# A change to a kernel

A Trainium2 kernel in Tile for eight cores. Each change is traced through the code before it is run; then its result is given, and at the end why.

## The inputs

From the reference program:

~~~python
D_MODEL = 1024
BATCH = 1
SEQ = 1024
DEPTH = 1
D_CONV = D_MODEL // 2
CONV_WIDTH = 31
M_INNER = D_MODEL // 2
M_HEADS = 4
M_HEAD_DIM = M_INNER // M_HEADS
QK_CONV_WIDTH = 4
CHUNK = 64
N_GROUPS = 4
E_PER_GROUP = 8
N_EXPERTS = N_GROUPS * E_PER_GROUP
TOP_K = 2
D_EXPERT = D_MODEL // 2
EXPERT_ROWS = 128
RMS_EPS = 1e-6
LN_EPS = 1e-5
IN_WIDTHS = (D_CONV, D_CONV, M_INNER, M_INNER, M_INNER, M_INNER, M_HEADS, M_HEADS, D_MODEL, D_MODEL)
D_IN = 2 * D_CONV + 4 * M_INNER + 2 * M_HEADS + 2 * D_MODEL
kernel_name = "hybrid_conformer_mlstm_hmoe_adaln"
_drawn_inputs = setup_float32
def setup_float32(seed: int = 0) -> dict:
    key = jax.random.key(0)
    ks = jax.random.split(key, 32)
    L, D = DEPTH, D_MODEL
    def nrm(k, shape, scale):
        return jax.random.normal(k, shape, jnp.float32) * scale
    b_if = jnp.concatenate([
        nrm(ks[6], (L, M_HEADS), 0.1),
        jnp.linspace(3.0, 6.0, M_HEADS, dtype=jnp.float32)[None, :] + nrm(ks[7], (L, M_HEADS), 0.1)], axis=-1)
    return {
        "x": nrm(ks[0], (BATCH, SEQ, D), 1.0),
        "c": nrm(ks[1], (BATCH, D), 1.0),
        "w_ada": nrm(ks[2], (L, D, 6 * D), 0.5 * D ** -0.5),
        "b_ada": nrm(ks[3], (L, 6 * D), 0.02),
        "g_norm1": 1.0 + nrm(ks[4], (L, D), 0.02),
        "w_in": nrm(ks[5], (L, D, D_IN), D ** -0.5),
        "b_if": b_if,
        "conv_dw_w": nrm(ks[8], (L, CONV_WIDTH, D_CONV), CONV_WIDTH ** -0.5),
        "conv_dw_b": nrm(ks[9], (L, D_CONV), 0.02),
        "conv_ln_g": 1.0 + nrm(ks[10], (L, D_CONV), 0.02),
        "conv_ln_b": nrm(ks[11], (L, D_CONV), 0.02),
        "w_conv_out": nrm(ks[12], (L, D_CONV, D), D_CONV ** -0.5),
        "qk_conv_w": nrm(ks[13], (L, QK_CONV_WIDTH, 2 * M_INNER), QK_CONV_WIDTH ** -0.5),
        "qk_conv_b": nrm(ks[14], (L, 2 * M_INNER), 0.02),
        "m_norm_g": 1.0 + nrm(ks[15], (L, M_INNER), 0.02),
        "w_m_out": nrm(ks[16], (L, M_INNER, D), M_INNER ** -0.5),
        "w_out": nrm(ks[17], (L, D, D), D ** -0.5),
        "g_norm2": 1.0 + nrm(ks[18], (L, D), 0.02),
        "w_rg": nrm(ks[19], (L, D, N_GROUPS), D ** -0.5),
        "b_rg": nrm(ks[20], (L, N_GROUPS), 0.01),
        "w_re": nrm(ks[21], (L, D, N_EXPERTS), D ** -0.5),
        "b_re": nrm(ks[22], (L, N_EXPERTS), 0.01),
        "w_e_gate": nrm(ks[23], (L, N_EXPERTS, D, D_EXPERT), D ** -0.5),
        "w_e_up": nrm(ks[24], (L, N_EXPERTS, D, D_EXPERT), D ** -0.5),
        "w_e_down": nrm(ks[25], (L, N_EXPERTS, D_EXPERT, D), D_EXPERT ** -0.5),
        "g_final": 1.0 + nrm(ks[26], (D,), 0.02),
    }
def setup_float32(seed=0):
    import zlib
    import numpy as np
    out = dict(_drawn_inputs(seed))
    spreads = {}
    factors = {'b_ada': 2.913,
     'g_norm1': 8.0,
     'conv_dw_b': 8.0,
     'conv_ln_g': 8.0,
     'conv_ln_b': 8.0,
     'qk_conv_b': 8.0,
     'm_norm_g': 8.0,
     'g_norm2': 5.55,
     'b_rg': 8.0,
     'b_re': 8.0,
     'g_final': 2.8}
    for name, (base, spread) in spreads.items():
        noise = np.random.default_rng([zlib.crc32(name.encode()), seed]).standard_normal(out[name].shape)
        drawn = base * np.exp(spread * noise) if base else spread * noise
        out[name] = __import__('jax').numpy.asarray(drawn.astype(out[name].dtype))
    for name, factor in factors.items():
        out[name] = (out[name] * factor).astype(out[name].dtype)
    return out
def setup_inputs():
    return {k: jnp.asarray(v).astype(jnp.bfloat16) for k, v in setup_float32(0).items()}
~~~

## The kernel

This version passes the check below. Parts that the changes do not touch are left out, as marked.

~~~python
import numpy as np
import concourse.bass as bass
from concourse import mybir
from concourse.libnrt import get_dma_mask_from_physical, logical_to_physical_core_id, PhysicalAddress
RG = [list(range(8))]
NEG = -1.0e30
def input_shard_spec():
    return {}
def _const_table():
    t = np.zeros((128, 384), np.float32)
    p = np.arange(128)
    t[:, 0:128] = np.eye(128)
    t[:, 128:256] = (p[:, None] <= p[None, :])
    t[:, 256:384] = (p[:, None] < p[None, :])
    return t
def _core_table():
    t = np.zeros((8, 128, 784), np.float32)
    p = np.arange(128)
    for c in range(8):
        par, head = c & 1, c >> 1
        t[c, :, 0] = (1 - par) * 128.0 ** -0.5
        t[c, :, 1] = par * 128.0 ** -0.5
# ... lines 23 to 32 left out
def kernel(tc, ins, outs):
# ... lines 34 to 36 left out
    AF, OP, AX = mybir.ActivationFunctionType, mybir.AluOpType, mybir.AxisListType
    V, S, G, T = nc.vector, nc.scalar, nc.gpsimd, nc.tensor
# ... lines 39 to 44 left out
    def bcast(ap, n):
        return ap.unsqueeze(len(ap.shape)).to_broadcast(list(ap.shape) + [n])
    def exch(o, i, pat, kind, **kw):
        with tc.collective(replica_groups=RG, shared_outs=[o], sems=1) as cc:
            (r,) = cc.sems
            inc = cc.remote_dma_broadcast_einops(o, i, remote_sem=r, **{kind: pat}, **kw)
            return cc.wait_inc(r, inc, acquire=[o])
    with (
        tc.sbuf_pool(name="keep", bufs=1) as K,
        tc.psum_pool(name="ps", bufs=8) as PS,
        tc.tile_pool(name="dr", bufs=1, space=bass.MemoryType.DRAM) as DR,
    ):
        def ps(shape, dt, name):
            return PS.tile(shape, dt, name=name, tag="b")
        def warm(src, n, behind=None):
            pw_ = ps([128, 512], f32, "pw_")
            for _ in range(n):
                i = T.matmul(pw_[:], idb[:], src, start=True, stop=True)
                if behind is not None:
                    follow(i, behind)
        F_ = tc.sbuf_pool(name="pf", bufs=1, side="right")
        PF = F_.__enter__()
        A = tc.sbuf_pool(name="pa", bufs=1)
        PA = A.__enter__()
        X_ = tc.sbuf_pool(name="px", bufs=1)
        PX = X_.__enter__()
        pidg = nc.gpsimd.partition_id()
        headg = (pidg >> 1).with_bounds(min_val=0, max_val=3)
        rowsA = PA.tile([64, 128], bf, name="rowsA")
        rowsB = PA.tile([64, 128], bf, name="rowsB")
        V.memset(rowsB[:], 0.0)
        def ld(dst, src, eng=None):
            return (eng or nc.sync).dma_start(out=dst, in_=src)
        r128 = lambda ap: ap.rearrange("(k p) -> k p", p=128)
        ct = K.tile([128, 384], f32, name="ct")
        wsrc = ins["w_ada"][0].rearrange("(k p) c -> p k c", p=128)
        wada1 = PX.tile([128, 8, 256], bf, name="wada1")
# ... lines 82 to 84 left out
        wr = PX.tile([128, 8, 840], bf, name="wr")
        wada2 = PX.tile([128, 8, 512], bf, name="wada2")
        def ldw(o, n, c0, eng):
            return ld(wr[:, :, o:o + n], w_in[0][:, ds(c0, n)].rearrange("(k p) c -> p k c", p=128), eng)
        pts = K.tile([128, 12], f32, name="pts")
# ... lines 90 to 97 left out
        for j in range(8):
            xt = PX.tile([128, 1024], bf, name="xt", bufs=7)
# ... lines 100 to 114 left out
        ldw(128, 128, 1536 + head * 128, nc.sync)
        late = ld(wada2[:], wsrc[:, :, ds(pid * 512 + 2048, 512)])
        pt = PA.tile([128, 784], f32, name="pt")
        ld(pt[:, 12:784], ptab[:, :, 12:784][ds(pid, 1)].rearrange("o p f -> (o p) f"))
        dww = PA.tile([128, 64], bf, name="dww")
        V.memset(dww[:], 0.0)
        ld(dww[0:31, :], ins["conv_dw_w"][0][:, ds(pid * 64, 64)])
        bdw = PA.tile([128, 64], bf, name="bdw")
        V.memset(bdw[:], 0.0)
        ld(bdw[0:1, :], ins["conv_dw_b"][0].rearrange("(o c) -> o c", o=1)[:, ds(pid * 64, 64)])
        bif8 = PA.tile([128, 8], bf, name="bif8")
        ld(bif8[:], ins["b_if"][0:1, :].to_broadcast([128, 8]))
        brt = PA.tile([128, 36], bf, name="brt")
        ld(brt[:, 0:4], ins["b_rg"][0:1, :].to_broadcast([128, 4]))
        ld(brt[:, 4:36], ins["b_re"][0:1, :].to_broadcast([128, 32]))
        xo = K.tile([128, 1024], bf, name="xo")
        ld(xo[:], x[0][ds(pid * 128, 128), :])
        wrt_b = PA.tile([128, 8, 36], bf, name="wrt_b")
# ... lines 133 to 135 left out
        def load_expert(pool, e, offs=None):
            out, dmas = [], []
            for q, (nm, key, kt, n) in enumerate((("wg", "w_e_gate", 8, 512), ("wu", "w_e_up", 8, 512), ("wd", "w_e_down", 4, 1024))):
                kw = {} if offs is None else {"offset": offs + 8192 * q}
                t = pool.tile([128, kt, n], bf, name=f"{nm}{e}", **kw)
                src = ins[key][0][ds(pid + 8 * e, 1)].rearrange("o (k p) f -> p (o k) f", p=128)
                for h in range(2):
                    sl = slice(h * kt // 2, (h + 1) * kt // 2)
                    dmas.append((t[:, sl, :], src[:, sl, :]))
                out.append(t)
            wts.append(out)
            return dmas
        def fill(pieces, behind=None):
            ds_ = [ld(*p) for p in pieces]
            if behind is not None:
                after(ds_, behind)
        def after(insts, name):
            for q in insts:
                tc.add_manual_dep(q.ins, name.ins.name, mybir.DependencyInfo(mybir.DependencyClass.Sync, mybir.DependencyReason.DATA), reason="order of loads")
        def follow(i, o):
            tc.add_manual_dep(i.ins, o.ins.name, mybir.DependencyInfo(mybir.DependencyClass.NoSync, mybir.DependencyReason.DATA), reason="order on the engine")
        wout = PF.tile([128, 8, 1024], fr, name="wout", offset=0)
        wo_src = ins["w_out"][0].rearrange("(k p) c -> p k c", p=128)
        ybufs = [DR.tile([1024, 512], bf, name=f"ybuf{h}") for h in range(2)]
        zt = PA.tile([128, 256], bf, name="zt")
# ... lines 161 to 164 left out
        idb = K.tile([128, 128], bf, name="idb")
        V.tensor_copy(idb[:], idf)
        nhf = K.tile([128, 8], f32, name="nhf")
        V.memset(nhf[:], -0.5)
        def rsq(out, ms, n=1):
            return G.tensor_tensor(out, ms, nhf[:, 0:n], op=OP.pow)
        cols = K.tile([128, 128], f32, name="cols")
        prc = ps([128, 8], bf, "prc")
        T.transpose(prc[:], rowsA[0:8, :], idb[0:8, 0:8])
        cc8 = PA.tile([128, 8], f32, name="cc8")
        V.tensor_copy(cc8[:], prc[:])
        sc = PA.tile([128, 8], f32, name="sc")
        th = PA.tile([128, 8], f32, name="th")
# ... lines 178 to 180 left out
        cs = PA.tile([128, 8, 2], f16, name="cs")
        V.tensor_copy(cs[:, :, 0], sc[:])
        V.tensor_tensor(cs[:, :, 1], sc[:], cs[:, :, 0], op=OP.subtract)
        def matvec(w, n, name):
            pm = ps([128, n, 2], f32, "pm" + name)
            for m in range(n):
                for k in range(8):
                    T.matmul(pm[:, m, :], w[:, k, 128 * m:128 * m + 128], cs[:, k, :], start=k == 0, stop=k == 7)
            snd = K.tile([128, n], f32, name="ms" + name)
            mt = PA.tile([128, n, 2], f32, name="mt" + name)
            V.tensor_copy(mt[:], pm[:])
            snd_i = V.tensor_tensor(snd[:], mt[:, :, 0], mt[:, :, 1], op=OP.add)
            if name == "1":
                after(xld, snd_i)
            rcv = K.tile([128, 8, n], f32, name="mr" + name)
            return rcv, exch(rcv[:], snd[:], "R p f -> S p R f", "repeat")
        mr1, mwait = matvec(wada1, 2, "1")
        pr = ps([128, 64], bf, "pr")
        T.transpose(pr[:], rowsA[:], idb[0:64, 0:64])
        V.tensor_copy(cols[:, 0:64], pr[:])
        warm(wada1[:, 0:2, :], 10)
        ss = PA.tile([128, 8], f32, name="ss")
        rstd = PA.tile([128, 8], f32, name="rstd")
        junk = PX.tile([128, 1024], bf, name="junk")
        xT = PX.tile([128, 8, 1024], fr, name="xT")
        xord, sq0, vts = [], [], []
        def x_tile(j):
            px = ps([128, 8, 128], bf, "px")
            for k in range(8):
                T.transpose(px[:, k, :], xts[j][:, 128 * k:128 * k + 128], idb[:])
            i = (V.tensor_copy if j > 1 else S.copy)(xT[:, :, 128 * j:128 * j + 128], px[:])
            xord.append(i)
            if j > 1:
                follow(i, scaled)
            i = S.activation(junk[:], xts[j][:], AF.Square, accum_out=ss[:, j:j + 1])
            if j:
                follow(i, xord[1])
            else:
                sq0.append(i)
        def rstd_half(h, behind=None):
            c = slice(4 * h, 4 * h + 4)
            i = G.tensor_scalar(rstd[:, c], ss[:, c], 1.0 / 1024, 1e-6, op0=OP.mult, op1=OP.add)
            if behind is not None:
                follow(i, behind)
            tc.add_manual_dep(i.ins, mwait.ins.name, mybir.DependencyInfo(mybir.DependencyClass.NoSync, mybir.DependencyReason.DATA), reason="after the exchange")
            return rsq(rstd[:, c], rstd[:, c], 4)
        rbc = PX.tile([128, 1024], f32, name="rbc")
        def rbc_half(h):
            p1 = ps([128, 512], f32, "p1")
            for j4 in range(4):
                j = 4 * h + j4
                T.matmul(p1[:, 128 * j4:128 * j4 + 128], rstd[:, j:j + 1].to_broadcast([128, 128]), idf, start=True, stop=True)
            S.copy(rbc[:, 512 * h:512 * h + 512], p1[:])
        mod = K.tile([128, 48], f32, name="mod")
        V.tensor_tensor(mod[:, 0:16], mr1[:].rearrange("p r f -> p (r f)"), cols[:, 16:32], op=OP.add)
        a1 = K.tile([128, 8], f32, name="a1")
        V.scalar_tensor_tensor(a1[:], mod[:, 8:16], 1.0, cols[:, 8:16], op0=OP.add, op1=OP.mult)
        sh16 = K.tile([128, 8], f16, name="sh16")
        V.tensor_copy(sh16[:], mod[:, 0:8])
        wc = PX.tile([128, 8, 384], fr, name="wc")
        wt = PX.tile([128, 8, 452], fr, name="wt")
        for k in range(8):
            scaled = V.tensor_scalar(wt[:, k, 0:448], wr[:, k, 384:832], a1[:, k:k + 1], None, op0=OP.mult)
        ifm = PA.tile([128, 8, 2, 4], f32, name="ifm")
        V.tensor_tensor(ifm[:], wr[:, :, 832:840].rearrange("p k (a b) -> p k a b", a=2),
                        pts[:, 4:12].rearrange("p (a b) -> p a b", a=2).unsqueeze(1).to_broadcast([128, 8, 2, 4]), op=OP.mult)
        ifs = PA.tile([128, 8, 2], f32, name="ifs")
        V.tensor_reduce(ifs[:], ifm[:], axis=AX.X, op=OP.add)
        ifb = PA.tile([128, 8, 2], bf, name="ifb")
        V.tensor_copy(ifb[:], ifs[:])
        V.tensor_tensor(ifs[:], ifs[:], bcast(a1[:], 2), op=OP.mult)
        V.tensor_copy(wt[:, :, 448:450], ifs[:])
        V.tensor_tensor(wt[:, :, 450:452], ifs[:], wt[:, :, 448:450].bitcast(f32), op=OP.subtract)
        sht = PX.tile([128, 452], f32, name="sht")
        vt = PA.tile([128, 8, 130], fr, name="vt")
        cst = PA.tile([128, 2], f32, name="cst")
        V.memset(cst[:, 0:1], 1.0)
        V.memset(cst[:, 1:2], 0.0)
        V.tensor_copy(vt[:, :, 128:130], cst[:].unsqueeze(1).to_broadcast([128, 8, 2]))
        gsend = PA.tile([128, 8, 320], f16, name="gsend")
        ift = PA.tile([128, 8, 4], f32, name="ift")
        def setup_columns():
            prb = ps([128, 64], bf, "prb")
            T.transpose(prb[:], rowsB[:], idb[0:64, 0:64])
            V.tensor_copy(cols[:, 64:128], prb[:])
            psh = ps([128, 4], f32, "psh")
            for g in range(3):
                for k in range(8):
                    T.matmul(psh[:, g:g + 1], wr[:, k, 128 * g:128 * g + 128], sh16[:, k:k + 1], start=k == 0, stop=k == 7)
            shc = PA.tile([128, 4], f32, name="shc")
            V.tensor_copy(shc[:, 0:3], psh[:, 0:3])
            V.tensor_scalar(shc[:, 3:4], shc[:, 2:3], 0.5, None, op0=OP.mult)
            nsh = PA.tile([128, 2], f32, name="nsh")
            V.tensor_scalar(nsh[:], shc[:, 0:2], -1.0, None, op0=OP.mult)
            qkb = PA.tile([128, 2], f32, name="qkb")
            V.tensor_reduce(qkb[:], cols[:, 78:86].rearrange("p (g w) -> p g w", g=2), axis=AX.X, op=OP.add)
            V.tensor_tensor(qkb[:], qkb[:], shc[:, 0:2], op=OP.mult)
            V.tensor_tensor(qkb[:], qkb[:], cols[:, 76:78], op=OP.add)
            pw = ps([128, 32], f32, "pw")
            dw2 = PA.tile([32, 128], bf, name="dw2")
            i = V.tensor_copy(dw2[:].rearrange("p (d c) -> p d c", d=2), dww[0:32, :].unsqueeze(1).to_broadcast([32, 2, 64]))
            follow(i, xord[7])
            T.matmul(pw[:], dw2[:], idb[0:32, 0:32], start=True, stop=True)
            wl = PA.tile([128, 32], f32, name="wl")
            V.tensor_scalar(wl[:], pw[:], 0.5, None, op0=OP.mult)
            wp = PA.tile([128, 16], f32, name="wp")
            V.memset(wp[:], 0.0)
            V.tensor_copy(wp[0:64, :], wl[0:64, 0:32:2])
            V.tensor_copy(wp[64:128, 1:16], wl[64:128, 1:31:2])
            D = PA.tile([128, 16, 64], f16, name="D")
            G.tensor_tensor(D[0:64], idf[0:64, 0:64].unsqueeze(1).to_broadcast([64, 16, 64]), bcast(wp[0:64, :], 64), op=OP.mult)
            G.tensor_tensor(D[64:128], idf[64:128, 64:128].unsqueeze(1).to_broadcast([64, 16, 64]), bcast(wp[64:128, :], 64), op=OP.mult)
            dqs = []
            for g in range(2):
                dq = PA.tile([128, 4, 128], f16, name=f"dq{g}")
                G.tensor_tensor(dq[:], idf.unsqueeze(1).to_broadcast([128, 4, 128]), bcast(cols[:, 78 + 4 * g:82 + 4 * g], 128), op=OP.mult)
                dqs.append(dq)
            return dict(shc=shc, nsh=nsh, qkb=qkb, D=D, dqs=dqs)
        x_tile(0)
        x_tile(1)
        follow(sq0[0], xord[1])
        pt_ = ps([128, 450], f32, "pt_")
        for k in range(8):
            l = sh16[:, k:k + 1].to_broadcast([128, 128])
            T.matmul(pt_[:, 0:448], l, wr[:, k, 384:832], start=k == 0, stop=k == 7)
        for k in range(8):
            l = sh16[:, k:k + 1].to_broadcast([128, 128])
            T.matmul(pt_[:, 448:450], l, ifb[:, k, :], start=k == 0, stop=k == 7)
        V.tensor_copy(sht[:, 0:450], pt_[:])
        V.memset(sht[:, 450:452], 0.0)
        x_tile(2)
        for j in range(8):
            if j < 5:
                x_tile(j + 3)
            if j == 0:
                p0i = rstd_half(0)
            if j == 4:
                p1i = rstd_half(1, p0i)
                for k in range(8):
                    i = ld(wout[:, k, :], wo_src[:, k, :], nc.gpsimd)
                    after([i], late)
                    follow(i, p1i)
            if j >= 2 and j % 2 == 0:
                for k in range((j - 2) // 2 * 3, min(8, (j - 2) // 2 * 3 + 3)):
                    follow(S.activation(wc[:, k, :], wr[:, k, 0:384], AF.Copy, scale=a1[:, k:k + 1]), vts[j - 2])
            if j == 5:
                sc_ = setup_columns()
            if j >= 6:
                rbc_half(j - 6)
            pz = ps([128, 452], f32, "pzt")
            for k in range(8):
                T.matmul(pz[:], xT[:, k, 128 * j:128 * j + 128], wt[:, k, :], start=k == 0, stop=k == 7)
            zj = PX.tile([128, 448], f32, name="zj", bufs=2)
            V.scalar_tensor_tensor(zj[:], pz[:, 0:448], rstd[:, j:j + 1], sht[:, 0:448], op0=OP.mult, op1=OP.add)
            V.scalar_tensor_tensor(ift[:, j, :], pz[:, 448:452], rstd[:, j:j + 1], sht[:, 448:452], op0=OP.mult, op1=OP.add)
            S.activation(gsend[:, j, :], zj[:, 128:448], AF.Tanh, scale=0.5)
            vts.append(S.copy(vt[:, j, 0:128], zj[:, 0:128]))
        shc, nsh, qkb, D, dqs = (sc_[k] for k in ("shc", "nsh", "qkb", "D", "dqs"))
        U = PA.tile([128, 1064], f16, name="U")
        V.memset(U[:, 0:33], 0.0)
        for h in range(2):
            hs = slice(512 * h, 512 * h + 512)
            pz = ps([128, 512], f32, "pz")
            for k in range(8):
                T.matmul(pz[:], wc[:, k, 256:384], xT[:, k, hs], start=k == 0, stop=k == 7)
            tz = PX.tile([128, 512], f32, name="tz", bufs=2)
            V.tensor_tensor(tz[:], pz[:], rbc[:, hs], op=OP.mult)
            tb = PX.tile([64, 512], f32, name="tb", bufs=2)
            S.activation(tb[:], tz[64:128, :], AF.Tanh, scale=0.5, bias=shc[64:128, 3:4])
            V.tensor_scalar(tz[0:64, :], tz[0:64, :], shc[0:64, 2:3], None, op0=OP.add)
            V.scalar_tensor_tensor(U[0:64, 32 + 512 * h:544 + 512 * h], tb[:], 1.0, tz[0:64, :], op0=OP.add, op1=OP.mult)
            S.copy(U[64:128, 33 + 512 * h:545 + 512 * h], U[0:64, 32 + 512 * h:544 + 512 * h])
        qk = []
        for g in range(2):
            raw = PA.tile([128, 1032], f16, name=f"raw{g}")
            V.tensor_copy(raw[:, 0:8], nsh[:, g:g + 1].to_broadcast([128, 8]))
            qk.append(raw)
        def qk_half(g, h):
            pz = ps([128, 512], f32, "pz")
            for k in range(8):
                T.matmul(pz[:], wc[:, k, 128 * g:128 * g + 128], xT[:, k, 512 * h:512 * h + 512], start=k == 0, stop=k == 7)
            V.tensor_tensor(qk[g][:, 8 + 512 * h:520 + 512 * h], pz[:], rbc[:, 512 * h:512 * h + 512], op=OP.mult)
        bsel = PA.tile([128, 2, 4], f32, name="bsel")
        i = V.tensor_tensor(bsel[:], bif8[:].rearrange("p (a b) -> p a b", a=2), pts[:, 4:12].rearrange("p (a b) -> p a b", a=2), op=OP.mult)
        follow(i, xord[7])
        bia = PA.tile([128, 2], f32, name="bia")
        V.tensor_reduce(bia[:], bsel[:], axis=AX.X, op=OP.add)
        ig = PA.tile([128, 2, 8], f32, name="ig")
        V.tensor_tensor(ig[:].rearrange("p a j -> p j a"), ift[:, :, 0:2], ift[:, :, 2:4], op=OP.add)
        V.tensor_tensor(ig[:], ig[:], bcast(bia[:], 8), op=OP.add)
        ab = PA.tile([128, 8], f32, name="ab")
        V.scalar_tensor_tensor(ab[:], ig[:, 1, :], -1.0, ig[:, 1, :], op0=OP.mult, op1=OP.max)
        S.activation(ab[:], ab[:], AF.Exp, scale=-1.0)
        S.activation(ab[:], ab[:], AF.Ln, bias=1.0)
        lf = PA.tile([128, 8], f32, name="lf")
        V.scalar_tensor_tensor(lf[:], ig[:, 1, :], 0.0, ab[:], op0=OP.min, op1=OP.subtract)
        qk_half(0, 0)
        pF = ps([8, 256], f32, "pF")
        T.matmul(pF[:, 0:128], lf[:], tri, start=True, stop=True)
        T.matmul(pF[:, 128:256], ig[:, 0, :], idf, start=True, stop=True)
        Fs = PA.tile([8, 256], f32, name="Fs")
        V.tensor_copy(Fs[:], pF[:])
        qk_half(0, 1)
        po = ps([8, 1], f32, "po")
        T.matmul(po[:], stri[0:8, 0:8], Fs[:, 127:128], start=True, stop=True)
        off = PA.tile([8, 1], f32, name="off")
        V.tensor_copy(off[:], po[:])
        F = PA.tile([8, 128], f32, name="F")
        V.tensor_scalar(F[:], Fs[:, 0:128], off[:], None, op0=OP.add)
        gr = PA.tile([8, 128], f32, name="gr")
        V.tensor_tensor(gr[:], Fs[:, 128:256], F[:], op=OP.subtract)
        cm = PA.tile([8, 128], f32, name="cm")
        V.tensor_tensor_scan(cm[:], gr[:], gr[:], 0.0, op0=OP.max, op1=OP.max)
        onesb = PA.tile([128, 128], bf, name="onesb")
        V.memset(onesb[:], 1.0)
        csend = PA.tile([128, 8, 64], f32, name="csend")
        pcv = ps([128, 8, 64], f32, "pcv")
        for j in range(8):
            for m in range(16):
                o = 32 + 128 * j - 2 * m
                T.matmul(pcv[:, j, :], U[:, o:o + 128], D[:, 15 - m, :], start=m == 0, stop=False)
            T.matmul(pcv[:, j, :], onesb[:], bdw[:], start=False, stop=True)
            if j == 3:
                ptm = ps([8, 8], f32, "ptm")
                T.matmul(ptm[:], cm[:, 127:128].to_broadcast([8, 8]), idf[0:8, 0:8], start=True, stop=True)
                tm = PA.tile([8, 8], f32, name="tm")
                V.tensor_tensor(tm[:], ptm[:], tri[0:8, 0:8], op=OP.mult)
                tms = PA.tile([8, 8], f32, name="tms")
                sl = PA.tile([8, 8], f32, name="sl")
                V.tensor_scalar(sl[:], tri[0:8, 0:8], -1.0, 1.0, op0=OP.mult, op1=OP.add)
                V.tensor_tensor(tms[:], ptm[:], sl[:], op=OP.mult)
                pmx = PA.tile([8, 1], f32, name="pmx")
                V.tensor_reduce(pmx[:], tms[:], axis=AX.X, op=OP.max)
                nM = PA.tile([8, 128], f32, name="nM")
                V.tensor_scalar(nM[:], cm[:], pmx[:], -1.0, op0=OP.max, op1=OP.mult)
                nmt = PA.tile([8, 128], f32, name="nmt")
                V.tensor_tensor(nmt[:], nM[:], F[:], op=OP.subtract)
        pnm = ps([128, 512], f32, "pnm")
        for i in range(4):
            T.matmul(pnm[:, 128 * i:128 * i + 128], pt[0:8, 272 + 128 * i:400 + 128 * i], nM[:], start=True, stop=True)
        nmb = PA.tile([128, 512], f32, name="nmb")
        S.copy(nmb[:], pnm[:])
        pgc = ps([128, 16], f32, "pgc")
        T.matmul(pgc[:, 0:8], gr[:], idf[0:8, 0:8], start=True, stop=True)
        T.matmul(pgc[:, 8:12], nmt[:], pt[0:8, 268:272], start=True, stop=True)
        gc = PA.tile([128, 12], f32, name="gc")
        V.tensor_copy(gc[:], pgc[:, 0:12])
        S.copy(csend[:], pcv[:])
        qk_half(1, 0)
        qk_half(1, 1)
        flo = PA.tile([128, 4], f32, name="flo")
        S.activation(flo[:], gc[:, 8:12], AF.Exp)
        dgA = PA.tile([128, 2, 512], f32, name="dgA")
        for a in range(2):
            V.tensor_tensor(dgA[:, a, :].rearrange("p (i t) -> p i t", i=4), nmb[:].rearrange("p (i t) -> p i t", i=4),
                            pt[:, 12 + 128 * a:140 + 128 * a].unsqueeze(1).to_broadcast([128, 4, 128]), op=OP.add)
        grcv = K.tile([128, 8, 320], f16, name="grcv")
        exch(grcv[:], gsend[:], "R p S f -> S p R f", "rearrange")
        def layer_stats(pool, src, n, out, name):
            st = pool.tile([128, 6], f32, name="bn" + name, bufs=2)
            V.bn_stats(st[:], src)
            V.bn_aggr(out, st[:])
        crcv = K.tile([128, 8, 64], f32, name="crcv")
        cwait = exch(crcv[:], csend[:], "R p S f -> S p R f", "rearrange")
        mv = PA.tile([128, 2], f32, name="mv")
        layer_stats(PA, crcv[:].rearrange("p r c -> p (r c)"), 512, mv[:], "c")
        rs = PA.tile([128, 1], f32, name="rs")
        V.tensor_scalar(rs[:], mv[:, 1:2], 1e-5, None, op0=OP.add)
        rsq(rs[:], rs[:])
        mr2, mwait2 = matvec(wada2, 4, "2")
        X_.__exit__(None, None, None)
        W_ = tc.sbuf_pool(name="pw", bufs=1, side="right", reuse_waits="tile")
        PW = W_.__enter__()
        Y_ = tc.sbuf_pool(name="py", bufs=1, reuse_waits="tile")
        PY = Y_.__enter__()
        wco = PW.tile([128, 4, 1024], bf, name="wco", offset=0)
        wcol = ld(wco[:], ins["w_conv_out"][0].rearrange("(k p) c -> p k c", p=128))
        wmo = PW.tile([128, 4, 1024], bf, name="wmo", offset=8192)
        wmol = ld(wmo[:], ins["w_m_out"][0].rearrange("(k p) c -> p k c", p=128))
        ex0 = load_expert(PW, 0, 16384)
        after([wcol], cwait)
        after([wmol], mwait2)
        fill(ex0[0:2], mwait2)
        Es = []
        for s in range(8):
            i0 = s // 2
            n = 512 - 128 * i0
            E = PY.tile([128, n], f32, name=f"E{s}")
            S.activation(E[:, 0:128], dgA[:, s % 2, 128 * i0:128 * i0 + 128], AF.Exp, bias=gc[:, s:s + 1])
            if n > 128:
                S.activation(E[:, 128:n], nmb[:, 128 * i0 + 128:512], AF.Exp, bias=gc[:, s:s + 1])
            Es.append(E)
        qT = PA.tile([128, 512], f16, name="qT")
        kT = PA.tile([128, 1024], f16, name="kT")
        for g in range(2):
            dq = dqs[g]
            for h in range(2):
                pq = ps([128, 512], f32, "pq")
                for w in range(4):
                    T.matmul(pq[:], dq[:, w, :], qk[g][:, 5 + w + 512 * h:517 + w + 512 * h], start=w == 0, stop=w == 3)
                if g == 1:
                    S.activation(kT[:, 512 * h:512 * h + 512], pq[:], AF.Silu, bias=qkb[:, 1:2])
                else:
                    qs = PY.tile([128, 2, 2, 128], f32, name="qs", bufs=2)
                    S.activation(qs[:].rearrange("p a b c -> p (a b c)"), pq[:], AF.Silu, bias=qkb[:, 0:1])
                    q0 = PY.tile([128, 2, 128], f32, name="q0", bufs=2)
                    V.tensor_scalar(q0[:], qs[:, :, 0, :], pts[:, 0:1], None, op0=OP.mult)
                    V.scalar_tensor_tensor(qT[:, 256 * h:256 * h + 256].rearrange("p (a c) -> p a c", a=2),
                                           qs[:, :, 1, :], pts[:, 1:2], q0[:], op0=OP.mult, op1=OP.add)
        un = PY.tile([128, 512], f32, name="un")
        V.tensor_scalar(un[:], crcv[:].rearrange("p r c -> p (r c)"), mv[:, 0:1], rs[:], op0=OP.subtract, op1=OP.mult)
        P = [PY.tile([128, 512 - 128 * (q // 2)], fr, name=f"P{q}") for q in range(8)]
        for s in range(8):
            i0 = s // 2
            n = 512 - 128 * i0
            pS = ps([128, 512], f32, "pS")
            T.matmul(pS[:, 0:n], kT[:, 128 * s:128 * s + 128], qT[:, 128 * i0:512], start=True, stop=True)
            V.tensor_tensor(P[s][:], pS[:, 0:n], Es[s][:], op=OP.mult)
        pu = ps([128, 4, 128], f32, "pu")
        uT = PY.tile([128, 4, 128], f32, name="uT")
        uh = PY.tile([128, 2, 4, 128], bf, name="uh")
        for k in range(4):
            T.transpose(pu[:, k, :], un[:, 128 * k:128 * k + 128], idf)
        for k in range(4):
            S.activation(uT[:, k, :], pu[:, k, :], AF.Silu, scale=cols[:, 64 + k:65 + k], bias=cols[:, 68 + k:69 + k])
        S.copy(uh[:, 0], uT[:])
        G.tensor_tensor(uh[:, 1], uT[:], uh[:, 0], op=OP.subtract)
        hs_ = PY.tile([128, 8, 128], f32, name="hs_")
        pav = [ps([128, 2, 130], f32, "pav") for _ in range(2)]
        for i in range(4):
            for s in range(2 * i + 2):
                o = 128 * (i - s // 2)
                T.matmul(pav[i // 2][:, i % 2, :], P[s][:, o:o + 128], vt[:, s, :], start=s == 0, stop=s == 2 * i + 1)
        pyas = []
        for h in range(2):
            hs = slice(512 * h, 512 * h + 512)
            pya = ps([128, 512], f32, "pya")
            for k in range(8):
                T.matmul(pya[:], uh[:, k // 4, k % 4, :], wco[:, k % 4, hs], start=k == 0, stop=k == 7)
            pyas.append(pya)
        den = PY.tile([128, 4], f32, name="den")
        for a in range(2):
            V.tensor_copy(den[:, 2 * a:2 * a + 2], pav[a][:, :, 128])
        V.scalar_tensor_tensor(den[:], den[:], -1.0, den[:], op0=OP.mult, op1=OP.max)
        V.tensor_tensor(den[:], den[:], flo[:], op=OP.max)
        V.reciprocal(den[:], den[:])
        dpar = PY.tile([128, 2, 4], f32, name="dpar")
        for a in range(2):
            V.tensor_scalar(dpar[:, a, :], den[:], pts[:, 2 + a:3 + a], None, op0=OP.mult)
        for i in range(4):
            for a in range(2):
                if a:
                    S.activation(hs_[:, 2 * i + a, :], pav[i // 2][:, i % 2, 0:128], AF.Copy, scale=dpar[:, a, i:i + 1])
                else:
                    evac = V.tensor_scalar(hs_[:, 2 * i + a, :], pav[i // 2][:, i % 2, 0:128], dpar[:, a, i:i + 1], None, op0=OP.mult)
        hrcv = K.tile([128, 8, 128], f32, name="hrcv")
        hwait = exch(hrcv[:], hs_[:], "R p S f -> S p R f", "rearrange")
        i = V.tensor_tensor(mod[:, 16:48], mr2[:].rearrange("p r f -> p (r f)"), cols[:, 32:64], op=OP.add)
        follow(i, evac)
        bc = K.tile([128, 5, 8], f32, name="bc")
        V.tensor_scalar(bc[:, 0, :], mod[:, 16:24], 0.5, None, op0=OP.mult)
        V.scalar_tensor_tensor(bc[:, 1, :], mod[:, 32:40], 1.0, cols[:, 86:94], op0=OP.add, op1=OP.mult)
        V.tensor_copy(bc[:, 2, :], mod[:, 24:32])
        V.tensor_copy(bc[:, 3, :], mod[:, 40:48])
        V.tensor_copy(bc[:, 4, :], cols[:, 94:102])
        t1s = []
        for h in range(2):
            pya = pyas[h]
            t1 = PY.tile([128, 512], f32, name="t1", bufs=2)
            t1i = V.scalar_tensor_tensor(t1[:].rearrange("p (r c) -> p r c", r=2), grcv[:, 2 * h:2 * h + 2, 0:256], 1.0,
                                   pya[:].rearrange("p (r c) -> p r c", r=2), op0=OP.add, op1=OP.mult)
            t1s.append(t1)
            follow(t1i, evac)
        wrt = K.tile([128, 8, 36], f32, name="wrt")
        G.tensor_copy(wrt[:], wrt_b[:])
        psb = ps([128, 36], f32, "psb")
        for k in range(8):
            T.matmul(psb[:], bc[:, 2, k:k + 1].to_broadcast([128, 128]), wrt[:, k, :], start=k == 0, stop=k == 7)
        brf = K.tile([128, 36], f32, name="brf")
        bcf = bc[:].rearrange("p m k -> p (m k)")
        hml = K.tile([128, 3, 40], bf, name="hml")
        hmr = K.tile([128, 40], f32, name="hmr")
        V.tensor_copy(hml[:, 0], bcf)
        V.tensor_tensor(hmr[:], bcf, hml[:, 0], op=OP.subtract)
        V.tensor_copy(hml[:, 1], hmr[:])
        V.tensor_tensor(hmr[:], hmr[:], hml[:, 1], op=OP.subtract)
        V.tensor_copy(hml[:, 2], hmr[:])
        sel = K.tile([120, 40], bf, name="sel")
        V.tensor_tensor(sel[:], idb[0:120, 0:40], idb[0:120, 40:80], op=OP.add)
        V.tensor_tensor(sel[:], sel[:], idb[0:120, 80:120], op=OP.add)
        phm = ps([120, 128], bf, "phm")
        T.transpose(phm[:], hml[:].rearrange("p a c -> p (a c)"), idb[:])
        hmT = K.tile([120, 128], bf, name="hmT")
        S.copy(hmT[:], phm[:])
        def row_bc(dst, m, behind=None, last=None):
            for h in range(2):
                pb = ps([128, 512], f32, "pb")
                for k4 in range(4):
                    c = 8 * m + 4 * h + k4
                    i = T.matmul(pb[:, 128 * k4:128 * k4 + 128], sel[:, c:c + 1].to_broadcast([120, 128]), hmT[:], start=True, stop=True)
                    if behind is not None:
                        follow(i, behind)
                i = S.copy(dst[:, 512 * h:512 * h + 512], pb[:])
                if behind is not None:
                    follow(i, last)
        def row_mm(m, h):
            pb = ps([128, 512], f32, "pb")
            for k4 in range(4):
                c = 8 * m + 4 * h + k4
                T.matmul(pb[:, 128 * k4:128 * k4 + 128], sel[:, c:c + 1].to_broadcast([120, 128]), hmT[:], start=True, stop=True)
            return pb
        row1 = PW.tile([128, 1024], f32, name="row1", offset=65536)
        row_bc(row1[:], 0)
        warm(xo[:, 0:512], 9)
        hm = PY.tile([128, 4, 128], f32, name="hm")
        hv = hrcv[:].rearrange("p (h a) c -> p h a c", a=2)
        V.tensor_tensor(hm[:], hv[:, :, 0, :], hv[:, :, 1, :], op=OP.add)
        mh = PY.tile([128, 4, 2], f32, name="mh")
        for h in range(4):
            layer_stats(PY, hm[:, h, :], 128, mh[:, h, :], "h")
        rh = PY.tile([128, 4], f32, name="rh")
        hstat = V.tensor_scalar(rh[:], mh[:, :, 1], 1e-5, None, op0=OP.add)
        rsq(rh[:], rh[:], 4)
        follow(V.tensor_tensor(brf[:], psb[:], brt[:], op=OP.add), hstat)
        for h in range(4):
            V.tensor_scalar(hm[:, h, :], hm[:, h, :], mh[:, h, 0:1], rh[:, h:h + 1], op0=OP.subtract, op1=OP.mult)
        ho = PY.tile([128, 512], f32, name="un")
        hdone = V.scalar_tensor_tensor(ho[:].rearrange("p (r c) -> p r c", r=8), grcv[:, :, 256:320], 1.0,
                               hm[:].rearrange("p h c -> p (h c)").rearrange("p (r c) -> p r c", r=8), op0=OP.add, op1=OP.mult)
        ph = ps([128, 4, 128], f32, "ph")
        hT = PY.tile([128, 2, 4, 128], bf, name="hT")
        for k in range(4):
            T.transpose(ph[:, k, :], ho[:, 128 * k:128 * k + 128], idf)
        mg5 = PY.tile([128, 4], f32, name="mg5")
        V.tensor_scalar(mg5[:], cols[:, 72:76], 0.5, None, op0=OP.mult)
        V.tensor_tensor(hT[:, 0], ph[:], bcast(mg5[:], 128), op=OP.mult)
        for k in range(4):
            V.scalar_tensor_tensor(hT[:, 1, k, :], ph[:, k, :], mg5[:, k:k + 1], hT[:, 0, k, :], op0=OP.mult, op1=OP.subtract)
        mg = PY.tile([128, 1024], f32, name="hs_")
        for h in range(2):
            hs = slice(512 * h, 512 * h + 512)
            pyb = ps([128, 512], f32, "pyb")
            for k in range(8):
                T.matmul(pyb[:], hT[:, k // 4, k % 4, :], wmo[:, k % 4, hs], start=k == 0, stop=k == 7)
            t2 = PY.tile([128, 512], f32, name="t2", bufs=2)
            V.scalar_tensor_tensor(t2[:].rearrange("p (r c) -> p r c", r=2), grcv[:, 4 + 2 * h:6 + 2 * h, 0:256], 1.0,
                                   pyb[:].rearrange("p (r c) -> p r c", r=2), op0=OP.add, op1=OP.mult)
            (V if h else G).tensor_tensor(mg[:, hs], t1s[h][:], t2[:], op=OP.add)
        pmTs = []
        for h in range(2):
            pmT = ps([128, 4, 128], f32, "pmT")
            if h:
# ... lines 633 to 640 left out
        B_ = tc.sbuf_pool(name="pb", bufs=1, reuse_waits="tile")
        PB = B_.__enter__()
        fill(ex0[2:], hwait)
        fill(load_expert(PW, 1, 40960), hwait)
        W2_ = tc.sbuf_pool(name="pw2", bufs=1, side="right", reuse_waits="tile")
        PW2 = W2_.__enter__()
        ex2 = load_expert(PW2, 2)
        fill(ex2[:4], hwait)
        gtb = K2.tile([128, 2, 1024], f32, name="gtb")
        rw = K2.tile([128, 8, 4], f32, name="rw")
        iot = K2.tile([128, 640], f16, name="iot")
        G.iota(iot[:], pattern=[[1, 640]], base=0, channel_multiplier=0, allow_small_or_imprecise_dtypes=True)
        base = K2.tile([128, 4], f32, name="base")
        G.iota(base[:], pattern=[[128, 4]], base=1, channel_multiplier=0, allow_small_or_imprecise_dtypes=True)
        tw = K2.tile([128, 8, 9], bf, name="tw")
# ... lines 656 to 658 left out
        wrg = K2.tile([128, 8, 36], f32, name="wrg")
        G.tensor_tensor(wrg[:], wrt[:], bcast(bc[:, 1, :], 36), op=OP.mult)
        mT = PB.tile([128, 8, 128], fr, name="mT")
        for h in range(2):
            (V.tensor_copy if h else S.copy)(mT[:, 4 * h:4 * h + 4, :], pmTs[h][:])
        rows2 = PB.tile([128, 2, 1024], f32, name="rows2")
        for q in range(4):
            S.copy(rows2[:, q // 2, 512 * (q % 2):512 * (q % 2) + 512], pbs[q][:])
        x1 = K2.tile([128, 1024], f32, name="x1")
        s22 = PB.tile([128, 2], f32, name="s22")
        xr = PB.tile([128, 1024], f32, name="xr")
        for h in range(2):
            hs = slice(512 * h, 512 * h + 512)
            py = ps([128, 512], f32, "py")
# ... lines 673 to 676 left out
            jk = PB.tile([128, 512], bf, name="jk")
            sqi = S.activation(jk[:], x1[:, hs], AF.Square, accum_out=s22[:, h:h + 1])
        G.tensor_tensor(xr[:, 0:512], x1[:, 0:512], rows2[:, 0, 0:512], op=OP.mult)
        x1T = PB.tile([128, 8, 128], f32, name="x1T")
# ... lines 681 to 686 left out
        s2 = PB.tile([128, 1], f32, name="s2")
# ... lines 688 to 692 left out
        h2b = PB.tile([128, 1024], bf, name="h2b")
# ... lines 694 to 696 left out
        h2all = DR.tile([1024, 1024], bf, name="h2all")
# ... lines 698 to 700 left out
        lg = PB.tile([128, 36], f32, name="lg")
        V.scalar_tensor_tensor(lg[:], pl[:], s2[:], brf[:], op0=OP.mult, op1=OP.add)
        gm = PB.tile([128, 1], f32, name="gm")
        V.tensor_reduce(gm[:], lg[:, 0:4], axis=AX.X, op=OP.max)
        oh = PB.tile([128, 4], f32, name="oh")
        V.tensor_scalar(oh[:], lg[:, 0:4], gm[:], None, op0=OP.is_equal)
        tg = PB.tile([128, 4], f32, name="tg")
        V.tensor_scalar(tg[:], lg[:, 0:4], gm[:], None, op0=OP.subtract)
        S.activation(tg[:], tg[:], AF.Tanh, scale=0.5)
        tq = PB.tile([128, 4], f32, name="tq")
# ... lines 711 to 713 left out
        pg = PB.tile([128, 1], f32, name="pg")
        V.tensor_reduce(pg[:], tg[:], axis=AX.X, op=OP.add)
        V.reciprocal(pg[:], pg[:])
        pen = PB.tile([128, 4], f32, name="pen")
        V.tensor_scalar(pen[:], oh[:], -1.0, -NEG, op0=OP.add, op1=OP.mult)
        lm = PB.tile([128, 4, 8], f32, name="lm")
# ... lines 720 to 722 left out
        m8 = PB.tile([128, 8], f32, name="m8")
        V.max(m8[:], lmf)
        dd = PB.tile([128, 2], f32, name="dd")
# ... lines 726 to 730 left out
        e1 = PB.tile([128, 32], f32, name="e1")
        e2 = PB.tile([128, 32], f32, name="e2")
        V.tensor_scalar(e1[:], lmf, m8[:, 0:1], dd[:, 0:1], op0=OP.is_equal, op1=OP.mult)
        V.tensor_scalar(e2[:], lmf, m8[:, 1:2], dd[:, 1:2], op0=OP.is_equal, op1=OP.mult)
        rsend = PB.tile([128, 8, 4], f32, name="rsend")
# ... lines 736 to 743 left out
        ex3 = load_expert(PF, 3, 0)
        fill(ex3[:2])
        B_.__exit__(None, None, None)
        M_ = tc.sbuf_pool(name="pm", bufs=1, reuse_waits="tile")
        PC = M_.__enter__()
        ones_b = PC.tile([128, 128], bf, name="ones_b")
        V.memset(ones_b[:], 1.0)
        stri_b = PC.tile([128, 128], bf, name="stri_b")
        V.tensor_copy(stri_b[:], stri)
        ind = PC.tile([128, 8, 4], bf, name="ind")
# ... lines 754 to 760 left out
        wtok = PC.tile([128, 8], f32, name="wtok")
# ... lines 762 to 765 left out
        rks = PC.tile([128, 9, 4], f32, name="rks")
        V.tensor_copy(rks[:], prk[:])
        rk = rks[:, 0:8, :]
        t0 = PC.tile([128, 8, 4], f32, name="t0")
        t1_ = PC.tile([128, 8, 4], f32, name="t1_")
        isx = PC.tile([128, 8, 4], f32, name="isx")
        slot = PC.tile([128, 8], f32, name="slot")
        slx = PC.tile([128, 8], f32, name="slx")
# ... lines 774 to 779 left out
        oh = PC.tile([128, 8, 512], bf, name="oh")
        for j in range(8):
            V.tensor_scalar(oh[:, j, :], iot[:, 0:512], slot[:, j:j + 1], None, op0=OP.is_equal)
        def index(p_, n, iug, ius, wsl, name, tiles=None):
            sl, ix = tiles or (PC.tile([128, n, 9], f32, name="sl" + name), PC.tile([128, n], f32, name="ix" + name))
            V.tensor_copy(sl[:], p_)
            V.scalar_tensor_tensor(ix[:], sl[:, :, 0], 128.0, sl[:, :, 1], op0=OP.mult, op1=OP.add)
            V.tensor_copy(iug[:], ix[:])
            V.tensor_scalar(ix[:], ix[:], 2048.0, None, op0=OP.add)
            V.scalar_tensor_tensor(ix[:], sl[:, :, 4], -2048.0, ix[:], op0=OP.mult, op1=OP.add)
            V.tensor_copy(ius[:], ix[:])
            V.tensor_tensor(wsl[:], sl[:, :, 2], sl[:, :, 3], op=OP.add)
            return sl
        gathers = []
        def fetch(iug, c, name, bufs=1, xg=None):
            xg = xg or PC.tile([128, 1024], bf, name=name, bufs=bufs)
            gathers.append(G.indirect_dma_start(out=xg[:], out_offset=None, in_=h2all[:], in_offset=bass.IndirectOffsetOnAxis(ap=iug[:, c:c + 1], axis=0)))
            return xg
        def scatter(ys, h, ius, c):
            return G.indirect_dma_start(out=ybufs[h][:], out_offset=bass.IndirectOffsetOnAxis(ap=ius[:, c:c + 1], axis=0),
                                        in_=ys[:], in_offset=None, bounds_check=1023, oob_is_err=False)
        turned = []
        def turn(xg, name, eng, bufs=1, xT=None):
            pxg = ps([128, 8, 128], bf, "pxg")
            for k in range(8):
                i = T.transpose(pxg[:, k, :], xg[:, 128 * k:128 * k + 128], idb[:])
            turned.append(i)
            xT = xT or PC.tile([128, 8, 128], bf, name=name, bufs=bufs)
            eng(xT[:], pxg[:])
            return xT
        def gate_up(e, xT, mask, name, bufs=1):
# ... lines 811 to 817 left out
            sg = PC.tile([128, 512], f32, name="sg" + name, bufs=bufs)
            if mask is None:
                S.activation(sg[:], pg_[:], AF.Silu)
            hb = PC.tile([128, 512], bf, name="hb" + name, bufs=bufs)
# ... lines 822 to 828 left out
        def turn_h(hb, hT, eng):
            phb = ps([128, 4, 128], bf, "phb")
            for f in range(4):
                T.transpose(phb[:, f, :], hb[:, 128 * f:128 * f + 128], idb[:])
            eng(hT, phb[:])
        iug = PC.tile([128, 4], u32, name="iug")
        ius = PC.tile([128, 4], u32, name="ius")
        wsl = PC.tile([128, 4], f32, name="wsl")
# ... lines 837 to 843 left out
        ov = PC.tile([128, 5], f32, name="ov")
        V.memset(ov[:, 0:1], 0.0)
        V.tensor_scalar(ov[:, 1:5], rks[:, 8, :], -128.0, 0.0, op0=OP.add, op1=OP.max)
        cn = PC.tile([1, 4], f32, name="cn")
# ... lines 848 to 852 left out
        cni = PC.tile([1, 1], i32, name="cni")
        V.scalar_tensor_tensor(cni[:], ov[0:1, 4:5], 16.0, cn[:, 0:1], op0=OP.mult, op1=OP.add)
        ovb = PC.tile([128, 4], f32, name="ovb")
# ... lines 856 to 860 left out
        ohxs = [PC.tile([128, 8, 128], bf, name=f"ohx{q}") for q in range(2)]
        xt_ = (PC.tile([128, 1], u32, name="ugx"), PC.tile([128, 1], u32, name="usx"), PC.tile([128, 1], f32, name="wsx"))
        slb = (PC.tile([128, 1, 9], f32, name="slx_"), PC.tile([128, 1], f32, name="ixx"))
        xgx = PC.tile([128, 1024], bf, name="xgx")
        xTx = PC.tile([128, 8, 128], bf, name="xTx")
        ya = PC.tile([128, 1024], f32, name="ya")
        follow(V.memset(ya[:], 0.0), slxi)
        def xindex(sx, ohx, behind=None):
            for j in range(8):
                V.tensor_scalar(ohx[:, j, :], iot[:, 0:128], sx[:, j:j + 1], None, op0=OP.is_equal)
            pix = ps([128, 1, 9], f32, "pi")
            for j in range(8):
                i = T.matmul(pix[:, 0, :], ohx[:, j, :], tw[:, j, :], start=j == 0, stop=j == 7)
                if behind is not None:
                    follow(i, behind)
            sl = index(pix[:], 1, *xt_, "x", slb)
            return xt_, sl, fetch(xt_[0], 0, None, xg=xgx)
        scat = [[], []]
        def apart(i, h):
            for o in scat[h]:
                tc.declare_no_dep(i.ins, o.ins, reason="the blocks of a core hold disjoint tokens")
            scat[h].append(i)
        def xpass(t, sl, e):
            hb = gate_up(e, xTx, sl[:, 0, 5 + e:6 + e], "x")
            hT = PC.tile([128, 4, 128], bf, name="hTx")
            turn_h(hb, hT[:], V.tensor_copy)
            for h in range(2):
                hs = slice(512 * h, 512 * h + 512)
                pd = ps([128, 512], f32, "pd")
                for f in range(4):
                    T.matmul(pd[:], hT[:, f, :], wts[e][2][:, f, hs], start=f == 0, stop=f == 3)
                V.scalar_tensor_tensor(ya[:, hs], pd[:], t[2][:], ya[:, hs], op0=OP.mult, op1=OP.add)
        def xout(t):
            for h in range(2):
                ys = PC.tile([128, 512], bf, name="ysx", bufs=2)
                V.tensor_tensor(ys[:], ya[:, 512 * h:512 * h + 512], gtb[:, 0, 512 * h:512 * h + 512], op=OP.mult)
                i = scatter(ys, h, t[1], 0)
                apart(i, h)
        word = nc.values_load(cni[0:1, 0:1], min_val=0, max_val=16399)
        with tc.If((word >> 4) > 128):
            slx2 = PC.tile([128, 8], f32, name="slx2")
# ... lines 902 to 911 left out
        t, sl, xg = first = xindex(slx, ohxs[0], turned[-1])
        fill(ex2[4:] + ex3[2:], gathers[-1])
        hall = PC.tile([128, 4, 4, 128], bf, name="oh")
        hbs = []
# ... lines 916 to 931 left out
        yrs = [PW.tile([128, 8, 512], bf, name=f"yr{h}", offset=8192 * h) for h in range(2)]
        with tc.collective(replica_groups=RG, shared_outs=[yrs[0][:], yrs[1][:]], sems=2) as cc:
            incs = []
            for h in range(2):
                hs = slice(512 * h, 512 * h + 512)
                for e in range(4):
                    ys = PC.tile([128, 512], bf, name="ys", bufs=4)
# ... lines 939 to 948 left out
        D_ = tc.sbuf_pool(name="pd", bufs=1, reuse_waits="tile")
        PC = D_.__enter__()
        x2 = PC.tile([128, 1024], f32, name="x2")
        x2g = PC.tile([128, 1024], f32, name="x2g")
        s33 = PC.tile([128, 2], f32, name="s33")
        for h in range(2):
# ... lines 955 to 965 left out
            jk2 = PC.tile([128, 512], bf, name="jk2")
            S.activation(jk2[:], x2[:, hs], AF.Square, scale=1.0 / 32, accum_out=s33[:, h:h + 1])
            half0 = V.tensor_tensor(x2g[:, hs], x2[:, hs], gtb[:, 1, hs], op=OP.mult)
        s3 = PC.tile([128, 1], f32, name="s3")
# ... lines 970 to 972 left out
        ob = [PC.tile([128, c.stop - c.start], bf, name=f"ob{i}") for i, c in enumerate(cuts)]
# ... lines 974 to 998 left out
~~~

## The check

Each version is built for the chip and then run in the instruction-level simulator with its race detector on. The run must end, and the outputs must be finite and agree with the reference within bounds. A version can fail by a data race, a semaphore race, a deadlock, NaN or inf, wrong values, a read of memory that it has not written, or a refusal by the build. The simulator fills memory that was never written with NaN and refuses most reads of bytes that still belong to an earlier tile. Tile gives a tile its slot at its first write; tiles of one tag take their slots in the order in which the code first writes them, while other ready work may be reordered; a deadlock over slots is found when the kernel is built.

## Change 1, to the kernel above

~~~diff
--- before.py
+++ after.py
@@ -447,7 +447,6 @@
         rs = PA.tile([128, 1], f32, name="rs")
         V.tensor_scalar(rs[:], mv[:, 1:2], 1e-5, None, op0=OP.add)
         rsq(rs[:], rs[:])
-        mr2, mwait2 = matvec(wada2, 4, "2")
         X_.__exit__(None, None, None)
         W_ = tc.sbuf_pool(name="pw", bufs=1, side="right", reuse_waits="tile")
         PW = W_.__enter__()
@@ -459,8 +458,8 @@
         wmol = ld(wmo[:], ins["w_m_out"][0].rearrange("(k p) c -> p k c", p=128))
         ex0 = load_expert(PW, 0, 16384)
         after([wcol], cwait)
-        after([wmol], mwait2)
-        fill(ex0[0:2], mwait2)
+        after([wmol], cwait)
+        fill(ex0[0:2], cwait)
         Es = []
         for s in range(8):
             i0 = s // 2
@@ -496,6 +495,7 @@
             pS = ps([128, 512], f32, "pS")
             T.matmul(pS[:, 0:n], kT[:, 128 * s:128 * s + 128], qT[:, 128 * i0:512], start=True, stop=True)
             V.tensor_tensor(P[s][:], pS[:, 0:n], Es[s][:], op=OP.mult)
+        mr2, _ = matvec(wada2, 4, "2")
         pu = ps([128, 4, 128], f32, "pu")
         uT = PY.tile([128, 4, 128], f32, name="uT")
         uh = PY.tile([128, 2, 4, 128], bf, name="uh")
~~~

### Trace

1. The diff, hunk by hunk.
   - Hunk 1 removes `mr2, mwait2 = matvec(wada2, 4, "2")` from just before `X_.__exit__`. It used PSUM tag "b" (`pm2`), `ms2`, `mr2`, `mt2` and one exchange semaphore.
   - Hunk 2 makes `wmol` and `ex0[0:2]` wait on `cwait` instead of `mwait2`.
   - Hunk 3 puts `mr2, _ = matvec(wada2, 4, "2")` after the loop that writes `P[s]`, before `pu`. The pools open there are K, PA, PW and PY. PX is closed.

2. Names. `mwait2` had two printed uses, and both are replaced. `mr2` is first read at `V.tensor_tensor(mod[:, 16:48], mr2[:]...`, after the new call. `cs` is a PA tile and PA is still open. `snd` and `rcv` come from K, and `mt` from PA. Names, shapes and engines are unchanged: 4 x 8 = 32 matmuls with N = 2, each of the 4 column groups closed before the next opens. This closes.

3. Does the weaker order on the loads expose anything? `cwait` ends the exchange of `csend`, whose result `crcv` feeds `layer_stats`. `wco`, `wmo` and `ex0` have separate offsets (0, 8192, 16384 upward) in PW. Their first reads are matmuls that depend on their own loads. The `after` edges are titled "order of loads", and `reuse_waits="tile"` governs former owners of the bytes. Nothing in the loads feeds the exchange, so this hunk makes no cycle by itself.

4. Semaphore of the moved exchange. `exch` takes its own `cc.sems`, and `wait_inc` names that `r` with `acquire=[o]`. `mr2` is acquired before `mod` reads it. The new order of exchanges, `crcv`, then `mr2`, then `hrcv`, is the same on every core. No new sharing appears.

5. Who owns the bytes of `wada2` at the new place? It is `wada2 = PX.tile([128, 8, 512], bf, ...)`, 8 x 512 x 2 = 8192 bytes per partition. `X_.__exit__(None, None, None)` runs before PY opens on the same side. In the old order all reads of `wada2` stood before the exit. Now all 32 matmuls stand after it.

6. Does PY reach those bytes? PX in code order: `wada1` is 4096, lines 82 to 84 are left out, `wr` is 8 x 840 x 2 = 13440, so `wada2` starts at 17536 or slightly later and ends near 25728. PY in code order: E0 to E7 take 2 x (2048 + 1536 + 1024 + 512) = 10240; `qs` with two buffers takes 4096, to 14336; `q0` takes 2048, to 16384; `un` takes 2048, to 18432. P0 occupies 18432 to 20480, P1 to 22528, P2 to 24064, P3 to 25600. If both pools lay tags out in code order, P0 to P3 lie on `wada2`. The exact addresses depend on the omitted lines and the allocator.

7. What orders `P[0]` against the moved reads? The release of a tile depends on all its accessors, and scheduling happens at the end of the context, so the 32 late matmuls count as accessors. With `reuse_waits="tile"`, the first write of P0 waits for the release of `wada2`, hence for matvec.

8. Can matvec run before P0 on its own? Its operands `wada2` and `cs` are ready early, so only its PSUM slot matters. `PS` has `bufs=8` and one tag "b". The loop makes eight `pS` tiles:
   - s=0: `pS` takes a bank, n=512, freed only after `V.tensor_tensor(P[0][:], pS...)`.
   - s=4: a fifth bank, n=256, read by the P4 product.
   - s=7: the eighth bank, n=128.
   - `pm2` is the ninth and needs the bank of s=0 back.
   
   Tiles of one tag are first written in code order, so `pm2` cannot go ahead of the `pS` tiles.

9. The cycle: P0's write waits for the release of `wada2`; that release waits for the matvec matmuls; they need `pm2`; `pm2` needs `pS` of s=0 freed; that bank is freed only by P0's write. Nothing breaks it. Such a slot cycle is found at build.

10. Could the overlap miss? If `wada2` lay above P7's end at 28672, only later PY tiles such as `hs_` would wait for it, and matvec would proceed. That layout would need slots following load order, behind `xt`. It stays possible but less likely. If the release ignored the late reads, the matmuls would instead read P's bytes, a stale-tile read.

11. Weighing. The load hunks and semaphores close. The moved reads of a PX tile after its pool closed are the deciding fault. With code-order placement and releases over all accessors, the forecast is a deadlock over slots found at the build; a read of bytes owned by another tile ranks second.

Verdict before the run: it deadlocks (chance of passing: 8 in 100).

### Result

The version deadlocked.

~~~text
concourse.bass_interp.DeadlockException: Deadlock detected!
Core 0, ins I-884, BassTilePoolBoundary (release boundary of pool px) from kernel.py::450 deadlocked waiting for instruction I-998, InstMatmult from kernel.py::188 to complete in instruction I-884
Core 0, ins I-884, BassTilePoolBoundary (release boundary of pool px) from kernel.py::450 deadlocked waiting for instruction I-999, InstMatmult from kernel.py::188 to complete in instruction I-884
Core 0, ins I-884, BassTilePoolBoundary (release boundary of pool px) from kernels/tile_own
~~~

## Trying a fix

Step 5 names the fault. I-884 is the release boundary of px at `X_.__exit__(None, None, None)`, kernel.py::450. It waits for I-998 and I-999, line 188 matmuls of the moved `matvec`, which read `wada2` behind that boundary. The third message line is cut. `wada2` needs a pool still open.

~~~diff
--- before.py
+++ after.py
@@ -84,5 +84,4 @@
         ld(wada1[:], wsrc[:, :, ds(pid * 256, 256)])
         wr = PX.tile([128, 8, 840], bf, name="wr")
-        wada2 = PX.tile([128, 8, 512], bf, name="wada2")
         def ldw(o, n, c0, eng):
             return ld(wr[:, :, o:o + n], w_in[0][:, ds(c0, n)].rearrange("(k p) c -> p k c", p=128), eng)
@@ -113,6 +112,5 @@
         ldw(320, 64, 512 + pid * 64, nc.sync)
         ldw(0, 128, 1024 + head * 128, nc.sync)
-        ldw(128, 128, 1536 + head * 128, nc.sync)
-        late = ld(wada2[:], wsrc[:, :, ds(pid * 512 + 2048, 512)])
+        late = ldw(128, 128, 1536 + head * 128, nc.sync)
         pt = PA.tile([128, 784], f32, name="pt")
         ld(pt[:, 12:784], ptab[:, :, 12:784][ds(pid, 1)].rearrange("o p f -> (o p) f"))
@@ -451,4 +449,6 @@
         W_ = tc.sbuf_pool(name="pw", bufs=1, side="right", reuse_waits="tile")
         PW = W_.__enter__()
+        wada2 = PW.tile([128, 8, 512], bf, name="wada2", offset=40960)
+        ld(wada2[:], wsrc[:, :, ds(pid * 512 + 2048, 512)])
         Y_ = tc.sbuf_pool(name="py", bufs=1, reuse_waits="tile")
         PY = Y_.__enter__()
~~~

No matvec read then touches px. `wada2` fills 40960 to 49152 of PW, exactly where `wg1` is written later, which waits for the matmuls. PA would likely overflow: its added 8192 bytes stay beside PY, PW, PF and K, about 220000 against about 212,800. PX shrinks, PW does not grow. The risk is a left-out use of `late`, `wada2` or that offset, or a second wait cycle hidden by the first. Chance of passing: 81 in 100.

The patched version passed the check.

The run confirms that `matvec` can stay behind the `P[s]` loop once `wada2` lies in an open pool; it was not run on a chip. The patch cures the fault for the check and gives up the early load. "No matvec read then touches px" is false: the first call still reads `wada1` there, before the exit. The space total rests partly on left-out lines, and no run tested the `PA` placement or the hunks singly.

## Why change 1 failed

The deciding rule is that a pool's release boundary waits for every accessor of its tiles, those written after the exit included. The message shows it for two matmuls, and it agrees with a release that depends on all accessors; the printed lines do not show what held those matmuls. Before the change, the call stood above `X_.__exit__`, so each read of `wada2` preceded the boundary.

On a chip. The build stops while the instructions are being ordered, so no program exists and nothing reaches a chip.

The trace in hindsight. Step 5 decided it: "all 32 matmuls stand after it", meaning after the exit. Steps 6 to 9 reach the deadlock by a narrower route, `P0` and the bank of `s=0`, while the message shows the boundary of the whole pool waiting. The patched version keeps `pm2` behind the eight `pS` tiles and passes, so the wait for a bank is harmless alone; whether it closed the cycle in the failing version stays unproved.

Step 6 rested on left-out lines and a guessed layout. Its sums recount correctly, but there `un` (16384 to 18432) already overlaps `wada2` from 17536, and P4 (25600 to 26624) overlaps its last 128 bytes. P5 to P7 clear it, so their products might free other banks for `pm2`. Neither step 8's claim that `pm2` needs the bank of `s=0` nor step 9's "Nothing breaks it" is shown by that layout.

Step 10's "matvec would proceed" is not settled, because no address enters the message. Its stale-tile read did not occur. Two slips do not touch the verdict: step 1's list of open pools leaves out `PF`, `PS` and `DR`, and step 3's "`cwait` ends the exchange" is loose, since `cc.wait_inc` by default only declares a count to come and executes nothing.

To carry over. When a call moves past a pool's `__exit__`, list each tile it reads and the pool that owns it. A read left after the exit of its own pool can make that pool's release boundary wait on an instruction that comes later.
